# A change to a kernel

A Trainium2 kernel in Tile. Each change is traced through the code before it is run; then its result is given, and at the end why.

## The inputs

From the reference program:

~~~python
D_MODEL = 1024
BATCH = 1
SEQ = 512
DEPTH = 2
DEC_BATCH = 8
DEC_SEQ = 4
PAST_LEN = 2048
PAGE_SIZE = 128
N_META = 16
N_A_LAYERS = DEPTH // 2
N_B_LAYERS = DEPTH - N_A_LAYERS
RW_HEAD = 64
RW_HEADS = D_MODEL // RW_HEAD
RW_DECAY_LORA = 64
RW_A_LORA = 64
RW_GATE_LORA = 128
GN_EPS = 64e-5
MLA_HEADS = D_MODEL // 128
QK_NOPE = 128
QK_ROPE = 64
V_HEAD = 128
KV_RANK = D_MODEL // 4
Q_RANK = 3 * D_MODEL // 8
ROPE_BASE = 10000.0
Q_BLOCK = 128
ATTN_SCALE = (QK_NOPE + QK_ROPE) ** -0.5
D_FF = 4 * D_MODEL
NORM_EPS = 1e-6
kernel_name = 'rwkv7_mla_yoco_decode_step'
~~~

The reference program's inputs, by name, type and shape:

~~~text
x_prompt: float32 [1, 512, 1024]
x_sample: float32 [8, 4, 1024]
state_wkv: float32 [1, 8, 16, 64, 64]
state_shift: float32 [1, 8, 1024]
cache_latent: float32 [160, 128, 256]
cache_krope: float32 [160, 128, 64]
page_table: int32 [8, 16]
meta_tokens: float32 [16, 1024]
rw_mu: float32 [1, 6, 1024]
rw_wr: float32 [1, 1024, 1024]
rw_wk: float32 [1, 1024, 1024]
rw_wv: float32 [1, 1024, 1024]
rw_wo: float32 [1, 1024, 1024]
rw_w0: float32 [1, 1024]
rw_w1: float32 [1, 1024, 64]
rw_w2: float32 [1, 64, 1024]
rw_a0: float32 [1, 1024]
rw_a1: float32 [1, 1024, 64]
rw_a2: float32 [1, 64, 1024]
rw_g1: float32 [1, 1024, 128]
rw_g2: float32 [1, 128, 1024]
rw_kk: float32 [1, 1024]
rw_ka: float32 [1, 1024]
rw_rk: float32 [1, 16, 64]
rw_lnx_g: float32 [1, 1024]
rw_lnx_b: float32 [1, 1024]
norm_mix: float32 [2, 1024]
norm_ffn: float32 [2, 1024]
ffn_up: float32 [2, 1024, 4096]
ffn_down: float32 [2, 4096, 1024]
kv_norm: float32 [1024]
w_dkv: float32 [1024, 256]
lat_norm: float32 [256]
w_kr: float32 [1024, 64]
w_uk: float32 [256, 8, 128]
w_uv: float32 [256, 8, 128]
w_dq: float32 [1, 1024, 384]
q_norm: float32 [1, 384]
w_uq: float32 [1, 384, 8, 192]
w_o_mla: float32 [1, 1024, 1024]
norm_final: float32 [1024]
~~~

## The kernel

This version passes the check below. Parts that the changes do not touch are left out, as marked.

~~~python
import math
from contextlib import ExitStack, contextmanager
import numpy as np
import concourse.bass as bass
import concourse.tile as tile
from concourse import mybir
F32 = mybir.dt.float32
F32R = mybir.dt.float32r
I32 = mybir.dt.int32
BF16 = mybir.dt.bfloat16
AF = mybir.ActivationFunctionType
ALU = mybir.AluOpType
AX = mybir.AxisListType
PSUM = bass.MemoryType.PSUM
DRAM = bass.MemoryType.DRAM
D = 1024
KT = 8
NMETA = 16
SEQ = 512
TP = SEQ + NMETA
DB = 8
DT = 4
TS = DB * DT
T = TP + TS
TH = T // 2
TA = 256
TPAD = 576
NCH = 9
C = 64
H = 16
NP = 8
NPAGE = 16
PAGE = 128
PAST = NPAGE * PAGE
NH = 8
RANK = 256
QR = 384
ROPE = 64
N1 = TP - NMETA + TS
N1H = N1 // 2
ATTN_SCALE = 192 ** -0.5
DECAY_C = math.exp(-0.5)
NORM_EPS = 1e-6
GN_EPS = 64e-5
VECS = ["mu0", "mu1", "mu2", "mu3", "mu4", "mu5", "w0", "a0", "kk", "ka", "rk", "lng", "lnb",
        "mix0", "mix1", "ffn0", "ffn1", "kvn", "fin"]
VI = {n: i for i, n in enumerate(VECS)}
def _fm(v):
    return np.ascontiguousarray(v.reshape(-1, 128).T)
def _wchunks(w, width=128):
    k, m = w.shape
    return w.reshape(k // 128, 128, m // width, width).transpose(2, 1, 0, 3).reshape(m // width, 128, -1)
# ... lines 53 to 66 left out
    same = (seq[:, None] == seq[None, :]) & (s[:, None] < 48) & (s[None, :] < 48)
# ... lines 68 to 78 left out
def _consts_mla():
# ... lines 80 to 82 left out
    pos = np.concatenate([np.arange(TP), np.tile(PAST + np.arange(DT), DB)]).astype(np.float32)
    ang = (pos[:, None] * inv[None, :]).astype(np.float32).astype(np.float64)
    c["cos"] = np.tile(np.cos(ang).T.astype(np.float32), (4, 1))
    c["sin"] = np.tile(np.sin(ang).T.astype(np.float32), (4, 1))
# ... lines 87 to 93 left out
def _masks_mla():
    q = np.arange(128)
    causal = np.where(q[None, :] <= q[:, None], 0.0, -1e30)
    own = np.zeros((2, 128, 32))
    for g in range(2):
        for r in range(128):
            b, t = 4 * g + r // 32, r % 4
            for k in range(32):
                own[g, r, k] = 0.0 if (k // 4 == b and k % 4 <= t) else -1e30
    m = np.concatenate([np.eye(128), causal, own[0], own[1]], 1)
    return m.astype(mybir.dt.np(BF16))
CONSTS = _consts()
COFF = {}
# ... lines 107 to 110 left out
CW = _o
def lay_out(a):
# ... lines 113 to 118 left out
    vec = [a["rw_mu"][0][m] for m in range(6)] + [a["rw_w0"][0], a["rw_a0"][0], a["rw_kk"][0], a["rw_ka"][0],
           a["rw_rk"][0].reshape(-1), a["rw_lnx_g"][0], a["rw_lnx_b"][0], a["norm_mix"][0], a["norm_mix"][1],
           a["norm_ffn"][0], a["norm_ffn"][1], a["kv_norm"], a["norm_final"]]
# ... lines 122 to 132 left out
    ch += f0
    pad = lambda c: np.concatenate([c, np.zeros(c.shape[:2] + (1024 - c.shape[2],), f)], 2)
    ch.append(_wchunks(a["w_dq"][0]))
    ch.append(_wchunks(a["w_dkv"]))
# ... lines 137 to 149 left out
    r["lorag"] = np.ascontiguousarray(_wchunks(a["rw_g2"][0]))
    st = a["state_wkv"][0].reshape(DB, NP, 2, 64, 64)
    r["state"] = np.ascontiguousarray(st.transpose(2, 4, 1, 0, 3)).reshape(128, NP, DB, 64)
    r["qng"] = _fm(a["q_norm"][0])
    r["latg"] = _fm(a["lat_norm"])
# ... lines 155 to 158 left out
    cl, ck = a["cache_latent"], a["cache_krope"]
    npg = cl.shape[0]
    lt = cl.reshape(npg, 64, 2, 2, 128).transpose(0, 4, 3, 2, 1).reshape(npg, 128, 256)
    kt = ck.reshape(npg, 64, 2, 64).transpose(0, 2, 3, 1).reshape(npg, 128, 64)
# ... lines 163 to 165 left out
    r["pt"] = np.ascontiguousarray(pt.reshape(1, -1))
    r["ptr"] = np.ascontiguousarray(np.repeat(pt.reshape(DB * NPAGE // 2, 2), 64, axis=1).T)
    r["g128"] = np.arange(128).astype(np.int32).reshape(128, 1)
    r["g64"] = (np.arange(128) % 64).astype(np.int32).reshape(128, 1)
    return r
OUT_SHAPES = {
    "o_shift": (128, KT, 9),
    "o_wkvp": (128, NP, 64),
    "o_wkvs": (128, NP, DB, 64),
    "o_lat": (128, 2, T),
    "o_kr": (64, T),
    "o_y": (128, KT, N1),
}
class Kern:
    NA, NB, NS, NM, NC = 21, 10, 9, 36, 22
    EARLY = 2
    wide = TPAD
    ORDER = ["B0 P C0 P D-1 A1 P E0 P"] * NP
    def __init__(self, tc, I, O):
        self.tc, self.nc, self.I, self.O = tc, tc.nc, I, O
        self.es = ExitStack()
        P = lambda **k: self.es.enter_context(tc.tile_pool(**k))
        self.cp = P(name="cp", bufs=1)
        self.wp = P(name="wp", bufs=2)
        self.ps = P(name="ps", bufs=2, space=PSUM)
        self.dr = P(name="dr", bufs=1, space=DRAM)
        self.xp = P(name="xp", bufs=1)
        self.wq, self.wi, self.pumps = [], 0, []
        r8 = lambda i: list(range(i, i + 8))
        up, dn = [r8(32), r8(40), r8(56), r8(72)], [r8(48), r8(64), r8(80), r8(88)]
        e = self.EARLY
        early = sum((up[q] + dn[q] for q in range(e)), [])
        late = up[e] + sum((up[q] + dn[q - 1] for q in range(e + 1, 4)), []) + dn[3]
        wo1 = list(range(28, 32))
        self.wseq = list(range(28)) + wo1 + early + wo1 + early + late
        self.wseq += range(96, I["wall"].shape[0])
        self.nw = len(self.wseq)
        self.npage = I["latT"].shape[0]
    def a(self, name, shape=None, dt=F32):
        return self.ap_.tile(shape or [128, self.wide], dt, tag="a", name=name)
    def b(self, name, shape):
        return self.bq_.tile(shape, F32, tag="b", name=name, bufs=self.nb)
    def s(self, name):
        return self.ap_.tile([128, 2, 64], F32, tag="s", name=name, bufs=self.NS)
    def ring(self, tag, name, shape, bufs, pool=None):
        return (pool or self.rp).tile(shape, F32, tag=tag, name=name, bufs=bufs)
    def f2(self, name, shape, dt=F32R):
        t = self.bq_.tile([shape[0], 2] + shape[1:], dt, tag="b", name=name, bufs=self.nb)
        return t[:, 0], t[:, 1]
    def q(self, st, name, shape):
        return self.a(name, shape) if st else self.ring("r", name, shape, NP)
    def xr(self, name, shape=None):
        return self.ring("x", name, shape or [128, TPAD], 2 * KT)
    def pt(self, p, name, shape=None):
        return self.a(name, shape)
    def keep(self, name, shape=None):
        return self.xp.tile(shape or [128, T], F32, tag="keep", name=name, bufs=KT)
    def c(self, name, shape=None, dt=F32):
        if self.cp_ is None:
            return self.a(name, shape, dt)
        return self.cp_.tile(shape or [128, self.wide], dt, tag="c", name=name)
    def pool(self, name, bufs=1, side=None):
        e = ExitStack()
        return e.enter_context(self.tc.tile_pool(name=name, bufs=bufs, side=side, reuse_waits="tile")), e
    def mm(self, n=TH):
        t = self.ps.tile([128, 1024], F32, tag="mm", name="mm", bufs=2)
        return t.rearrange("p (h n) -> p h n", n=512)[:, :, :n]
    def sm(self):
        return self.ps.tile([128, 512], F32, tag="sm", name="sm", bufs=4)
    def prefetch(self, keep=None):
        if self.wi >= self.nw:
            return
        nc, i = self.nc, self.wi
        self.wi += 1
        raw = self.wp.tile([128, 1024], F32, tag="raw", name=f"raw{i}", bufs=2)
        nc.sync.dma_start(raw, self.I["wall"][self.wseq[i]])
        tile = keep or (lambda n: self.wp.tile([128, 1024], F32R, tag=n, name=f"{n}{i}"))
        hi, lo = tile("whi"), tile("wlo")
        nc.scalar.copy(hi, raw)
        nc.vector.tensor_sub(lo, raw, hi.bitcast(F32))
        self.wq.append((hi, lo))
    def next_w(self, width=128, used=1024):
        while not self.wq:
            self.prefetch()
        hi, lo = self.wq.pop(0)
        self.prefetch()
        return tuple(t[:, :used].rearrange("p (k m) -> p k m", m=width) for t in (hi, lo))
    def mm3(self, v, w, xs, off, n, first=True, last=True):
        nc = self.nc
        wh, wl = w
        for k, (xh, xl) in enumerate(xs):
            for e, (wt, xt) in enumerate(((wh, xh), (wh, xl), (wl, xh))):
                for h in range(2):
                    nc.tensor.matmul(v[:, h, :], wt[:, k, :], xt[:, off + h * n: off + (h + 1) * n],
                                     start=(first and k == 0 and e == 0), stop=(last and k == len(xs) - 1 and e == 2))
    def pmul(self, out, a, b):
        self.nc.gpsimd.tensor_mul(out, a, b)
    def mmk(self, v, w, xs):
        wh, wl = w
        for k, (xh, xl) in enumerate(xs):
            for e, (wt, xt) in enumerate(((wh, xh), (wh, xl), (wl, xh))):
                self.nc.tensor.matmul(v, wt[:, k, :], xt, start=(k == 0 and e == 0), stop=(k == len(xs) - 1 and e == 2))
    def mmf(self, v, lhs, rhs, n, start=True, stop=True):
        for h in range(2):
            self.nc.tensor.matmul(v[:, h, :], lhs, rhs[:, h * n:(h + 1) * n], start=start, stop=stop)
    def vec(self, name, k):
        i = VI[name] * KT + k
        return self.vecs[:, i:i + 1]
    def vecall(self, name):
        return self.vecs[:, VI[name] * KT:(VI[name] + 1) * KT]
    def low(self):
        tc = self.tc
        @contextmanager
        def lane():
            old = tc.cur_priority
            tc.cur_priority = self.lane
            yield
            self.lane = tc.cur_priority
            tc.cur_priority = old
        return lane()
    def pump(self, n):
        while n > 0 and self.pumps:
            try:
                next(self.pumps[0])
                n -= 1
            except StopIteration:
                self.pumps.pop(0)
    def split(self, hi, lo, src, gain=None):
        nc = self.nc
        if gain is None:
            nc.scalar.copy(hi, src)
            nc.vector.tensor_sub(lo, src, hi.bitcast(F32))
        else:
            nc.scalar.activation(hi, src, AF.Copy, scale=gain)
            nc.vector.scalar_tensor_tensor(lo, src, gain, hi.bitcast(F32), ALU.mult, ALU.subtract)
    def rsqrt(self, out, psv, scale, bias, power=-0.5):
        nc = self.nc
        nc.scalar.activation(out.rearrange("p (h n) -> p h n", h=2), psv, AF.Ln, scale=scale, bias=bias)
        nc.scalar.activation(out, out, AF.Exp, scale=power)
    def setup(self):
        nc, cp, I = self.nc, self.cp, self.I
        nc.scalar.preload_act_table_set("natural_log_exp_and_others")
        self.vecs = cp.tile([128, len(VECS) * KT], F32, name="vecs")
        self.cst = cp.tile([128, CW], F32, name="cst")
# ... lines 310 to 318 left out
        self.eps = cp.tile([128, 3], F32, name="eps")
# ... lines 320 to 322 left out
        self.neg = cp.tile([128, 3 * KT], F32, name="neg")
# ... lines 324 to 326 left out
    def rwkv(self):
        nc, tc, I, O, dr = self.nc, self.tc, self.I, self.O, self.dr
        cst = self.k
        ident = cst["ident"]
        hv = lambda t: t[:, :T].rearrange("p (h n) -> p h n", n=TH)
        c9 = lambda t: t.rearrange("p (c n) -> p c n", n=64)
        halves = (slice(0, 64), slice(64, 128))
        W_D = dr.tile([NCH, 128, H, 128], F32, name="W_D")
        R_D = dr.tile([NCH, 128, NP, 64], F32, name="R_D")
        AK_D = dr.tile([NCH, 128, H, 64], F32, name="AK_D")
        V_D = dr.tile([NCH, 128, NP, 64], F32, name="V_D")
        VF_D = dr.tile([NP, 128, T], F32, name="VF_D")
        BV_D = dr.tile([NP, 128, T], F32, name="BV_D")
        A_D = dr.tile([2, 2, 4, 8, 64, 64], F32, name="A_D")
        At_D = dr.tile([2, 8, 64, 64], F32, name="At_D")
        X_D = [dr.tile([2, 2, 4, 8, 32, 32], F32, name=f"X_D{i}") for i in range(2)]
        XT_D = [dr.tile([2, 4, 8, 32, 32], F32, name=f"XT_D{i}") for i in range(2)]
        X16_D = dr.tile([3, 2, 8, 16, 16], F32, name="X16_D")
        LE = self.cp.tile([128, NP, 17], F32, name="LE")
# ... lines 346 to 354 left out
        def pair(name, k):
            return tuple(self.rp.tile([128, T], F32R, tag="x", name=f"{name}{i}{k}", bufs=2 * KT) for i in "hl")
        def mix(m, k, a=0, b=T, t=None):
            t = self.a(f"mx{m}_{k}") if t is None else t
            nc.vector.scalar_tensor_tensor(t[:, a:b], xx[k][:, a:b], self.vec(f"mu{m}", k), xn[k][:, a:b], ALU.mult, ALU.add)
            return t
        def mixs(m, k, hl, a=0, b=T, t=None):
            t = mix(m, k, a, b, t)
            self.split(hl[0][:, a:b], hl[1][:, a:b], t[:, a:b])
        xv = [pair("xv", k) for k in range(KT)]
        V = [self.a(f"V{p}") for p in range(NP)]
# ... lines 366 to 378 left out
        held = lambda n: self.bq_.tile([128, 1024], F32R, tag="b", name=n, bufs=self.nb)
# ... lines 380 to 382 left out
        def values(acc, w, k, i):
            xh, xl = xv[k]
            s = spans[i]
            for p in range(4):
                for e, (wt, xt) in enumerate(((w[0], xh), (w[0], xl), (w[1], xh))):
                    nc.tensor.matmul(acc[p][i], wt[:, k % 2, 128 * p:128 * p + 128], xt[:, s], start=(k == 0 and e == 0), stop=(k == KT - 1 and e == 2))
        def accs():
            acc = []
            for p in range(2):
                t = self.ps.tile([128, 1024], F32, tag="mm", name="mm", bufs=2)
                acc.append((t[:, 0:TA], t[:, 512:512 + T - TA]))
            return acc + [(self.sm()[:, :TA], self.sm()[:, :T - TA]) for p in range(2)]
        def leave(acc, half, i):
            for p in range(4):
                (nc.scalar.copy if p % 2 else nc.vector.tensor_copy)(V[4 * half + p][:, spans[i]], acc[p][i])
# ... lines 398 to 447 left out
        nc.scalar.activation(hv(hg), vg, AF.Exp, scale=-1.0)
# ... lines 449 to 470 left out
        xr, xk = [], []
# ... lines 472 to 475 left out
        for p in range(NP):
# ... lines 477 to 484 left out
            xk.append((self.xp.tile([128, T], F32R, tag="keep", name=f"xkh{p}", bufs=KT), self.a(f"xkl{p}", dt=F32R)))
            mixs(2, p, (xk[p][0], xk[p][1][:, :T]), t=self.a(f"mx2{p}"))
        def inverse(st):
            N = [self.q(st, f"N{st}{i}", [128, 16, 32]) for i in range(2)]
            X = self.b(f"X{st}", [128, 32, 32])
            nc.gpsimd.memset(X, 0.0)
            nc.gpsimd.memset(X.rearrange("p a b -> p (a b)")[:, 0:1024:33], 1.0)
            src = A_D[st].rearrange("q r c s t -> (q r c) s t")
            for i in range(2):
                for b in range(2):
                    nc.sync.dma_start(N[i][64 * b:64 * b + 64], src[:, 32 * b + 16 * i:32 * b + 16 * i + 16, 32 * b:32 * b + 32])
            yield
            for j in range(31):
                n = 31 - j
                tmp = self.a("itmp")[:, :(j + 1) * n].rearrange("p (a b) -> p a b", b=n)
                nr = N[j // 16][:, j % 16:j % 16 + 1, j + 1:32]
                nc.vector.tensor_mul(tmp, X[:, 0:j + 1, j:j + 1].to_broadcast([128, j + 1, n]), nr.to_broadcast([128, j + 1, n]))
                nc.vector.tensor_sub(X[:, 0:j + 1, j + 1:32], X[:, 0:j + 1, j + 1:32], tmp)
                yield
            nc.sync.dma_start(X_D[st].rearrange("b q r c s t -> (b q r c) s t"), X)
            XT = self.b(f"XT{st}", [128, 32, 32])[0:64]
            nc.vector.tensor_copy(XT, X[0:64].rearrange("p s t -> p t s"))
            nc.sync.dma_start(XT_D[st].rearrange("q r c s t -> (q r c) s t"), XT)
            yield
        def inverse_tail():
            t = self.a("N16")
            N = t[0:48, 0:256].rearrange("p (a b) -> p a b", b=16)
            t = self.a("X16")
            X = t[0:48, 0:256].rearrange("p (a b) -> p a b", b=16)
# ... lines 514 to 531 left out
        G = [dict() for _ in range(NP)]
        def sigm(rows, lw2, bias, out_bias, t):
            z = self.mm()
            for h in range(2):
                nc.tensor.matmul(z[:, h, :], lw2[rows], hw[rows, h * TH:(h + 1) * TH], start=True, stop=True)
            nc.scalar.activation(hv(t), z, AF.Exp, scale=-1.0, bias=bias)
            nc.gpsimd.memset(t[:, T:], 0.0)
            nc.scalar.activation(t[:, :T], t[:, :T], AF.Ln, bias=1.0)
            nc.scalar.activation(t[:, :T], t[:, :T], AF.Exp, scale=-1.0, bias=out_bias)
            return t
        def stage_a(p):
            g = G[p]
            lw2 = self.ring("lw", f"lw{p}", [128, 128], 2, self.ap_)
            nc.sync.dma_start(lw2, I["lora2"][p])
            lw, L = self.xr("lw"), self.xr("L")
            sigm(halves[0], lw2, self.neg[:, p:p + 1], self.eps[:, 2:3], lw)
            g["av"] = av = sigm(halves[1], lw2, self.neg[:, KT + p:KT + p + 1], 0.0, self.xr("av"))
            nc.vector.tensor_tensor_scan(L, cst["d0"], lw, 0.0, ALU.mult, ALU.add)
            nc.gpsimd.tensor_sub(lw, L, lw)
            g["lam"] = lam = self.xr("lam")
            nc.scalar.activation(lam, L, AF.Exp, scale=-1.0)
            nc.scalar.activation(L, L, AF.Exp)
            nc.scalar.activation(lw, lw, AF.Exp, scale=-1.0)
            g["ilam"], g["lamp"] = L, lw
            nc.gpsimd.tensor_copy(LE[:, p, 0:8], lam[:, 63:512:64])
            nc.gpsimd.tensor_copy(LE[:, p, 8:17], lam[:, TP - 1:T:DT])
            g["fac"] = fac = self.a("fac")
            nc.vector.tensor_scalar(fac, av, self.vec("ka", p), self.neg[:, 2 * KT + p:2 * KT + p + 1], ALU.mult, ALU.add)
        def stage_b(p):
            g = G[p]
            g["s0"] = s0 = self.a(f"s0_{p}", [128, DB, 64])
            nc.sync.dma_start(s0, I["state"][:, p])
            w = self.next_w()
            kv = self.mm()
            self.mm3(kv, w, xk, 0, TH)
            g["kkr"], g["ks"] = kkr, ks = self.xr(f"kkr{p}"), self.xr("ks")
            nc.gpsimd.memset(kkr[:, T:], 0.0)
            nc.gpsimd.memset(ks[:, T:], 0.0)
            nc.scalar.activation(hv(kkr), kv, AF.Copy, scale=self.vec("kk", p))
            nc.vector.tensor_mul(hv(ks), kv, hv(g["fac"]))
            g["sq"] = sq = g["fac"]
            nc.scalar.square(sq[:, :T], kkr[:, :T])
        def headsum(src):
            z = self.mm()
            self.mmf(z, cst["bd"], src, TH)
            return z
        def stage_c1(p):
            g = G[p]
            z = headsum(g["sq"])
            nrm = self.a("nrm")
            nc.scalar.activation(hv(nrm), z, AF.Ln)
            nc.scalar.activation(nrm[:, :T], nrm[:, :T], AF.Exp, scale=-0.5)
            nc.vector.scalar_tensor_tensor(g["kkr"][:, :T], nrm[:, :T], 1e12, g["kkr"][:, :T], ALU.min, ALU.mult)
        def stage_c2(p):
            g = G[p]
            kkr, ks, av, rs = g["kkr"], g["ks"], g["av"], rr[p]
            g["AK"] = AK = self.b(f"AK{p}", [128, NCH, 2, 64])
            g["QR"] = QR = self.b(f"QR{p}", [128, NCH, 2, 64])
            nc.vector.tensor_mul(QR[:, :, 0, :], c9(kkr), c9(g["lamp"]))
            nc.vector.tensor_mul(av, av, kkr)
            il = c9(g["ilam"])
            for h2, hs in enumerate(halves):
                nc.vector.tensor_mul(AK[hs, :, h2, :], c9(av)[hs], il[hs])
                self.pmul(AK[hs, :, 1 - h2, :], c9(ks)[hs], il[hs])
            nc.vector.tensor_mul(QR[:, :, 1, :], c9(rs), c9(g["lam"]))
            nc.sync.dma_start(R_D[:, :, p, :].rearrange("c k t -> k c t"), QR[:, :, 1, :])
            nc.vector.scalar_tensor_tensor(rs[:, :T], rs[:, :T], self.vec("rk", p), ks[:, :T], ALU.mult, ALU.mult)
            vv = g["av"]
            nc.sync.dma_start(vv[:, :T], VF_D[p])
            z = headsum(rs)
            nc.vector.tensor_mul(hv(vv), z, hv(vv))
            nc.gpsimd.dma_start(BV_D[p], vv[:, :T])
            rr[p] = None
        def stage_d(p):
            g = G[p]
            AK, QR = g["AK"], g["QR"]
            for c0, cn in ((0, 4), (4, 4), (8, 1)):
                sc = self.b(f"sc{p}_{c0}", [128, 4, 2, 128])[:, :cn] if cn > 1 else self.a(f"sc{p}_{c0}", [128, 1, 2, 128])
                m = cst["mask"] if c0 < 8 else cst["maskt"]
                qs = [self.sm(), self.sm()]
                for c in range(cn):
                    for h2, hs in enumerate(halves):
                        nc.tensor.matmul(qs[h2][:, c * 128:(c + 1) * 128], AK[hs, c0 + c].rearrange("p a n -> p (a n)"),
                                         QR[hs, c0 + c].rearrange("p a n -> p (a n)"), start=True, stop=True)
                for h2, hs in enumerate(halves):
                    nc.vector.tensor_mul(sc[:, :, h2, :], qs[h2][:, :cn * 128].rearrange("p (a n) -> p a n", n=128),
                                         m.unsqueeze(1).to_broadcast([128, cn, 128]))
                    if c0 < 8:
                        nc.sync.dma_start(A_D[p // 4, h2, p % 4, c0:c0 + cn].rearrange("c s t -> s c t"), sc[hs, :, h2, 0:64])
                    else:
                        nc.sync.dma_start(At_D[h2, p], sc[hs, 0, h2, 0:64])
                    nc.scalar.copy(sc[hs, :, h2, 0:64], QR[hs, c0:c0 + cn, 0, :])
                nc.gpsimd.dma_start(W_D[c0:c0 + cn, :, 2 * p:2 * p + 2, :].rearrange("c s h t -> s c (h t)"),
                                    sc.rearrange("p c h t -> p c (h t)"))
            ak8 = AK[:, 0:8].rearrange("p c a n -> p c (a n)")
            self.pmul(ak8, ak8, LE[:, p, 0:8].unsqueeze(2).to_broadcast([128, 8, 128]))
            stage_s(p)
            akt = self.b(f"akt{p}", [128, NCH, 128])
            for w in range(3):
                q = self.sm()
                for c in range(3):
                    nc.tensor.transpose(q[:, c * 128:(c + 1) * 128], AK[:, 3 * w + c].rearrange("p a n -> p (a n)"), ident)
                nc.scalar.copy(akt[:, 3 * w:3 * w + 3, :], q[:, :384].rearrange("p (c n) -> p c n", n=128))
            nc.sync.dma_start(AK_D[:, :, 2 * p:2 * p + 2, :].rearrange("c s h k -> s c (h k)"), akt)
            G[p] = None
        TT = [None, None]
        Of = {}
        ch, gate = [[None] * 9, [None] * 9], {}
        def merge(st):
            if st:
                TT[st] = ts = [self.ring("r", f"TT1{i}", [128, 8, 64], NP) for i in range(4)]
            else:
                bt = [self.b(f"TT0{i}", [128, 2, 8, 64]) for i in range(2)]
                TT[st] = ts = [bt[i // 2][:, i % 2] for i in range(4)]
            n12 = [self.q(st, f"n12_{st}{i}", [128, 2, 8, 32]) for i in range(2)]
            xt = [self.q(st, f"xt_{st}{i}", [128, 2, 8, 32]) for i in range(2)]
            rc = lambda v: v.rearrange("r c s t -> s (r c) t")
            ac = lambda v: v.rearrange("p r c t -> p (r c) t")
            for i in range(2):
                for par in range(2):
                    o = 64 * par
                    nc.sync.dma_start(ac(n12[i][o:o + 32]), rc(A_D[st, par, 2 * i:2 * i + 2, :, 0:32, 32:64]))
                    nc.sync.dma_start(ac(xt[i][o:o + 32]), rc(XT_D[st][par, 2 * i:2 * i + 2]))
            for i in range(4):
                for o in (0, 64):
                    nc.gpsimd.memset(ts[i][o + 32:o + 64, :, 0:32], 0.0)
                    for b in range(2):
                        bs = slice(32 * b, 32 * b + 32)
                        nc.sync.dma_start(ts[i][o + 32 * b:o + 32 * b + 32, :, bs], X_D[st][b, o // 64, i].rearrange("c s t -> s c t"))
            yield
            for i in range(2):
                n, x = ac(n12[i]), ac(xt[i])
                z = self.sm()
                for q in range(16):
                    for o in (0, 64):
                        nc.tensor.matmul(z[o + 32:o + 64, 32 * q:32 * q + 32], n[o:o + 32, q, :], x[o:o + 32, q, :], start=True, stop=True)
                zs = self.q(st, "zs", [128, 512])
                for o in (0, 64):
                    nc.scalar.mul(zs[o + 32:o + 64], z[o + 32:o + 64], -1.0)
                yield
                y = self.sm()
                for q in range(16):
                    for o in (0, 64):
                        nc.tensor.matmul(y[o:o + 32, 32 * q:32 * q + 32], zs[o + 32:o + 64, 32 * q:32 * q + 32], ts[2 * i + q // 8][o + 32:o + 64, q % 8, 32:64],
                                         start=True, stop=True)
                for r in range(2):
                    for o in (0, 64):
                        nc.vector.tensor_copy(ts[2 * i + r][o:o + 32, :, 32:64], y[o:o + 32, 256 * r:256 * r + 256].rearrange("p (a b) -> p a b", b=32))
                yield
        def pk(q, n):
            return q[:, 0:64 * n].rearrange("p (a n) -> p a n", n=64)
        def load_chunk(st, c):
            d = ch[st][c] = {"S": [None, None]}
            ps = slice(4 * st, 4 * st + 4)
            if c < 8:
                d["W"] = tuple(self.xr(f"W{st}_{c}{i}", [128, 4, 128]) for i in range(2))
                d["V"] = v = self.xr(f"SUV{st}_{c}", [128, 4, 2, 64])
                d["AK"] = self.xr(f"AKc{st}_{c}", [128, 8, 64])
                d["R"] = self.ring("r", f"R{st}_{c}", [128, 4, 64], NP)
            else:
                d["W"] = tuple(self.a(f"Wt{st}{i}", [128, 4, 128]) for i in range(2))
                d["V"] = v = self.a(f"SUVt{st}", [128, 4, 2, 64])
                d["AK"] = self.a(f"AKt{st}", [128, 8, 64])
                d["R"] = self.a(f"Rt{st}", [128, 4, 64])
            for i in range(2):
                gate[st, c] = nc.sync.dma_start(d["W"][i], W_D[c, :, 8 * st + 4 * i:8 * st + 4 * i + 4, :])
            nc.sync.dma_start(v[64:128, :, 0, :], V_D[c, 64:128, ps, :])
            nc.sync.dma_start(v[0:64, :, 1, :], V_D[c, 0:64, ps, :])
            nc.sync.dma_start(d["AK"], AK_D[c, :, 8 * st:8 * st + 8, :])
            nc.sync.dma_start(d["R"], R_D[c, :, ps, :])
        def together(*gens):
            gens = list(gens)
            while gens:
                for t in list(gens):
                    for _ in range(t[1]):
                        try:
                            next(t[0])
                        except StopIteration:
                            gens.remove(t)
                            break
        def solve(W, V, T_of, prs):
# ... lines 713 to 716 left out
            for i, pr, par in heads:
                nc.tensor.matmul(q[halves[par], i * 64:i * 64 + 64], W[pr // 2][:, 2 * (pr % 2) + par, 0:64], V[:, pr, par, :], start=True, stop=True)
            rb = self.s("rb")
            nc.scalar.copy(rb, pk(q, n))
            yield
            q = self.sm()
            for i, pr, par in heads:
                nc.tensor.matmul(q[halves[par], i * 64:i * 64 + 64], T_of(pr)[halves[par]], rb[halves[par], i, :], start=True, stop=True)
            nc.vector.tensor_scalar_mul(V[halves[0], vs, 0, :], pk(q, n)[halves[0]], -1.0)
            nc.scalar.mul(V[halves[1], vs, 1, :], pk(q, n)[halves[1]], -1.0)
            yield
            return heads, vs
        def chunk(st, c, hf):
            d = ch[st][c]
            W, V, AK, R = (d[k] for k in ("W", "V", "AK", "R"))
# ... lines 732 to 734 left out
            for i, pr, par in heads:
                nc.tensor.matmul(q[halves[par], i * 64:i * 64 + 64], AK[:, 2 * pr + par, :], V[:, pr, par, :], start=True, stop=True)
            SL = self.s("SL")
            p0 = 4 * st + 2 * hf
# ... lines 739 to 743 left out
                    nc.vector.tensor_add(nxt["V"][hs, vs, par, :], pk(q, 2)[hs], SL[hs])
# ... lines 745 to 755 left out
        def chunks(st):
            load_chunk(st, 0)
            load_chunk(st, 1)
            d = ch[st][0]
            for hf in range(2):
                d["S"][hf] = self.s("Sp")
                nc.gpsimd.memset(d["S"][hf], 0.0)
            for par in range(2):
                nc.gpsimd.memset(d["V"][halves[par], :, par, :], 0.0)
            yield
            for c in range(8):
                if c % 4 == 0:
                    for p, t in zip((4 * st, 4 * st + 2), self.f2(f"Of{st}_{c}", [128, 2, TA if c == 0 else T - TA], F32)):
                        Of[p, 64 * c] = t
                live = [chunk(st, c, 0), chunk(st, c, 1)]
                while live:
                    for g in list(live):
                        try:
                            next(g)
                        except StopIteration:
                            live.remove(g)
                    yield
                if c + 2 < 9:
                    load_chunk(st, c + 2)
                if c < 7:
                    ch[st][c] = None
        SQ = self.a("SQ", [128, NP, 2, TS])
        def stage_s(p):
            s0, QR = G[p]["s0"], G[p]["QR"]
            q = self.sm()
            qv = q[:, 0:2 * TS].rearrange("p (m t) -> p m t", t=TS)
            for b in range(DB):
                bs = slice(DT * b, DT * b + DT)
                for hs in halves:
                    nc.tensor.matmul(qv[hs, :, bs], s0[hs, b, :], QR[hs, 8, :, NMETA + DT * b:NMETA + DT * b + DT], start=True, stop=True)
            nc.scalar.copy(SQ[:, p], qv)
        def tail(st):
# ... lines 793 to 795 left out
            QR = self.a("QRt", [128, 4, 2, NMETA])
            RS = self.a("RS", [128, 4, 48])
# ... lines 798 to 810 left out
            for pr, par in heads:
                hs = halves[par]
                nc.tensor.matmul(qv[hs, pr], Sp[pr // 2][hs, pr % 2, :], QR[hs, pr], start=True, stop=True)
            for par in range(2):
                hs = halves[par]
                for i in range(2):
                    nc.vector.tensor_copy(wv[i][hs, :, par, 0:NMETA], qv[hs, 2 * i:2 * i + 2, 0, :])
# ... lines 818 to 828 left out
            for pr, par in heads:
                hs = halves[par]
                o = q[hs, pr * 64:pr * 64 + 48]
                nc.tensor.matmul(o, V[:, pr, par, :], W[pr // 2][:, 2 * (pr % 2) + par, 64:112], start=True, stop=False)
                nc.tensor.matmul(o, ident[hs, 64 * par:64 * par + 64], RS[hs, pr, 0:48], start=False, stop=True)
            for i in range(2):
                nc.scalar.copy(Of[4 * st + 2 * i, TA][:, :, 512 - TA:T - TA], pk(q, 4)[:, 2 * i:2 * i + 2, 0:48])
            yield
        def states(st):
            d = ch[st][8]
            V, AK, Sp = d["V"], d["AK"], d["S"]
            for pr in range(4):
                p = 4 * st + pr
                qa, qb = self.sm(), self.sm()
                s0 = self.a("s0", [128, DB, 64])
                nc.sync.dma_start(s0, I["state"][:, p])
                for par in range(2):
                    hs = halves[par]
                    uvm = self.a("uvm", [128, 9, 64])
                    self.pmul(uvm, V[:, pr, par:par + 1, :].to_broadcast([128, 9, 64]), cst["seqm"].unsqueeze(2).to_broadcast([128, 9, 64]))
                    um = uvm.rearrange("p a b -> p (a b)")
                    nc.tensor.matmul(qb[hs, 0:512], AK[:, 2 * pr + par, :], um[:, 64:576], start=True, stop=True)
                    nc.tensor.matmul(qa[hs, 0:64], AK[:, 2 * pr + par, :], um[:, 0:64], start=True, stop=True)
                Sn = self.a("Sn", [128, 9, 64])
                nc.vector.tensor_add(Sn[:, 0, :], qa[:, 0:64], Sp[pr // 2][:, pr % 2, :])
                nc.vector.tensor_add(Sn[:, 1:9, :], qb.rearrange("p (b n) -> p b n", n=64), s0)
                self.pmul(Sn, Sn, LE[:, p, 8:17].unsqueeze(2).to_broadcast([128, 9, 64]))
                nc.gpsimd.dma_start(O["o_wkvp"][:, p, :], Sn[:, 0, :])
                nc.gpsimd.dma_start(O["o_wkvs"][:, p], Sn[:, 1:9, :])
                yield
        self.lane = tc.cur_priority + 20000
        c0 = chunks(0)
        NPUMP = [0, 0, 0, 0, 4, 4, 4, 4]
        stages = dict(A=stage_a, B=stage_b, C=stage_c1, E=stage_c2, D=stage_d)
        stage_a(0)
        for p in range(NP):
            for o in self.ORDER[p].split():
                if o == "P":
                    self.pump(NPUMP[p])
                    continue
                i = p + int(o[1:])
                if 0 <= i < NP - (o[0] == "D"):
                    stages[o[0]](i)
                    if o[0] == "D" and i == 3:
                        inv0 = inverse(0)
                        next(inv0)
                        self.pumps += [inv0, merge(0)]
        self.pump(99)
        stage_d(NP - 1)
        oo, x = {}, []
        self.x = x
        def out(p, a, b):
            n = b - a
            both = range(2)
            gt = lambda c: tc.issue_after(gate[p // 4, c].ins)
            bv = [self.a(f"bv{p + i}_{a}") for i in both]
            for i in both:
                with gt(2 if a == 0 else 5):
                    nc.sync.dma_start(bv[i][:, :n], BV_D[p + i, :, a:b])
            sh = [128, 2, n]
            cen, sq = self.a("cen", sh), self.a("sqo", sh)
            v = self.mm(n)
            for i in both:
                nc.tensor.matmul(v[:, i, :], cst["bd"], Of[p, a][:, i, :], start=True, stop=True)
            for i in both:
                nc.vector.scalar_tensor_tensor(cen[:, i, :], v[:, i, :], -1.0 / 64, Of[p, a][:, i, :], ALU.mult, ALU.add)
            nc.scalar.square(sq, cen)
            yield
            v = self.mm(n)
            for i in both:
                nc.tensor.matmul(v[:, i, :], cst["bd"], sq[:, i, :], start=True, stop=True)
            nc.scalar.activation(sq, v, AF.Ln, scale=1.0 / 64, bias=self.eps[:, 1:2])
            nc.scalar.activation(sq, sq, AF.Exp, scale=-0.5)
            for i in both:
                nc.vector.scalar_tensor_tensor(cen[:, i, :], cen[:, i, :], self.vec("lng", p + i), sq[:, i, :], ALU.mult, ALU.mult)
                nc.vector.scalar_tensor_tensor(cen[:, i, :], cen[:, i, :], self.vec("lnb", p + i), bv[i][:, :n], ALU.add, ALU.add)
            yield
            v = self.mm(n)
            for i in both:
                lg2 = self.ring("lw", f"lg{p + i}_{a}", [128, 128], 2, self.ap_)
                nc.sync.dma_start(lg2, I["lorag"][p + i])
                nc.tensor.matmul(v[:, i, :], lg2, hg[:, a:b], start=True, stop=True)
            nc.vector.tensor_mul(cen, v, cen)
            f2 = self.f2(f"oo{p}_{a}", [128, 2, n])
            for i in both:
                o = f2[i]
                self.split(o[:, 0], o[:, 1], cen[:, i, :])
                oo[p + i, a] = o
            yield
        def wo0():
            for j in range(4):
                w = self.next_w(256)
                for i in range(2):
                    m = 2 * j + i
                    t = self.keep(f"x{m}")
                    with tc.issue_after(gate[1, 1].ins):
                        nc.sync.dma_start(t[:, :T], I["x"][:, m, :])
# ... lines 926 to 935 left out
        self.rs = self.xp.tile([128, T], F32, name="rs")
# ... lines 937 to 959 left out
        FA, FB, FC = 0, 1, 1
        def run(*gens):
            for g in gens:
                yield from g
        SEG = ((0, TA), (TA, T))
# ... lines 965 to 972 left out
        for _ in range(FA):
            next(f)
        live = run(inv, merge(1))
        for i, _ in enumerate(live):
# ... lines 977 to 979 left out
        for _ in it:
            pass
        c1 = chunks(1)
        for _ in range(21):
# ... lines 984 to 986 left out
        for _ in f:
# ... lines 988 to 992 left out
        def last():
            yield from tail(1)
            together((out(4, TA, T), 1), (out(6, TA, T), 1), (fa, 1))
            yield
            yield from states(1)
        together((last(), 1), (fa, 1))
        for _ in wo1(TA, T):
            pass
        rsk.close()
    def begin(self, off, names):
        self.pst = dict(off=off, names=names, acc=None, out={n: [] for n in names})
# ... lines 1004 to 1020 left out
    def stat(self, power):
        s = self.pst
        n = (T - s["off"]) // 2
        v = self.mm(n)
        self.mmf(v, self.k["ones"], s["acc"], n)
        r = self.a("rstd")
        self.rsqrt(r[:, :2 * n], v, 1.0 / D, self.eps[:, 0:1], power)
        return r
    def stat_seg(self, a, b):
        n = b - a
        nc, v = self.nc, self.mm(n)
        nc.tensor.matmul(v[:, 0, :], self.k["ones"], self.acc[:, a:b], start=True, stop=True)
        nc.scalar.activation(self.rs[:, a:b], v[:, 0, :], AF.Ln, scale=1.0 / D, bias=self.eps[:, 0:1])
        nc.scalar.activation(self.rs[:, a:b], self.rs[:, a:b], AF.Exp, scale=-1.0)
# ... lines 1035 to 1064 left out
    def ffn(self, l, off, nxt):
# ... lines 1066 to 1068 left out
        hv = lambda t: t[:, :n2].rearrange("p (h n) -> p h n", n=n)
        SEG = ((0, TA), (TA, T)) if l == 0 else ((off, off + n), (off + n, T))
# ... lines 1071 to 1102 left out
        def down(hid, last):
            for m in range(KT):
                w = self.next_w()
                v = self.mm(n)
                self.mm3(v, w, hid, 0, n)
                t = self.c("fd")
                nc.vector.tensor_mul(hv(t), v, hv(rs[0]))
                nc.vector.tensor_add(x[m][:, off:T], x[m][:, off:T], t[:, :n2])
                if last:
                    self.post(m)
# ... lines 1113 to 1125 left out
    def mla(self):
        nc, tc, I, O, x = self.nc, self.tc, self.I, self.O, self.x
        ident = self.k["ident"]
        mp = self.mp
        mk = mp.tile([128, 320], BF16, name="mk")
        nc.sync.dma_start(mk, I["maskm"])
        idb, causal = mk[:, 0:128], mk[:, 128:256]
        sml = mp.tile([128, 8], F32, name="sml")
# ... lines 1134 to 1136 left out
        ptt = mp.tile([1, DB * NPAGE], I32, name="ptt")
        nc.sync.dma_start(ptt, I["pt"])
        idx = mp.tile([128, DB * NPAGE // 2 + 1], I32, name="idx")
# ... lines 1140 to 1144 left out
        pidx = mp.tile([128, DB * NPAGE + 1], I32, name="pidx")
# ... lines 1146 to 1153 left out
        rot = mp.tile([128, 128], F32, name="rot")
        nc.sync.dma_start(rot, I["constm"][:, 2 * T:])
        def hv(t, n, off=0):
            return t[:, off:off + 2 * n].rearrange("p (h n) -> p h n", n=n)
        def rope(dst, src, off, n):
            v = self.mm(n)
            self.mmf(v, rot, src, n)
            t = self.c("rt")
            nc.vector.tensor_mul(hv(t, n), v, hv(sin, n, off))
            nc.vector.tensor_mul(dst[:, :2 * n], src[:, :2 * n], cos[:, off:off + 2 * n])
            nc.vector.tensor_add(dst[:, :2 * n], dst[:, :2 * n], t[:, :2 * n])
# ... lines 1165 to 1178 left out
        xq, xk = self.pst["out"]["mix1"], self.pst["out"]["kvn"]
# ... lines 1180 to 1210 left out
        def latents():
            rl = rms(lat, TH, RANK)
            for m in range(2):
                nc.vector.scalar_tensor_tensor(lat[m][:, :T], lat[m][:, :T], latg[:, m:m + 1], rl[:, :T], ALU.mult, ALU.mult)
                nc.gpsimd.dma_start(O["o_lat"][:, m, :], lat[m][:, :T])
                hi, lo = self.a(f"lath{m}", dt=F32R), self.a(f"latl{m}", dt=F32R)
                self.split(hi[:, :TP], lo[:, :TP], lat[m][:, :TP])
                ls.append((hi, lo))
# ... lines 1219 to 1243 left out
        def page(name):
            return mp.tile([128, 2, 320], F32, tag="page", name=name, bufs=16)
        def half_k(t):
            return t.rearrange("p a b -> p (a b)")[:, 0:512]
        qlT = mp.tile([128, 2, DB, 32], F32, name="qlT")
# ... lines 1249 to 1259 left out
        qrs = mp.tile([128, 2, DB, 32], F32, name="qrs")
# ... lines 1261 to 1265 left out
        latS = mp.tile([32, RANK], F32, name="latS")
# ... lines 1267 to 1270 left out
        olT = mp.tile([128, 2, 2, 128], F32, name="olT")
        KB = [(0, 16)] + [(16 + 128 * i, 128) for i in range(4)]
        kn, V, oo = [], [], [None] * NH
# ... lines 1274 to 1277 left out
        Vm = [mp.tile([80, 256], F32R, name=f"Vm{i}") for i in range(2)]
        Pm = [mp.tile([80, SEQ], F32R, name=f"Pm{i}") for i in range(2)]
# ... lines 1280 to 1314 left out
        def value_block(o, wh, wl, b):
            k0, kw = KB[b]
            for k in range(2):
                lh, ll = ls[k]
                for e, (w, l) in enumerate(((wh, lh), (wh, ll), (wl, lh))):
                    nc.tensor.matmul(o, l[:, k0:k0 + kw], w[:, 2 + k, :], start=(k == 0 and e == 0), stop=(k == 1 and e == 2))
        sp = mp
        def scores(h, i):
# ... lines 1323 to 1325 left out
            pt = self.ps.tile([128, 1024], F32, tag="mm", name="mm", bufs=2)
# ... lines 1327 to 1340 left out
            st = sp.tile([128, 2], F32, tag="pst", name="pst", bufs=6)
# ... lines 1342 to 1347 left out
        def prompt_weights():
            t1, t2, t3 = self.a("PT1", [128, SEQ]), self.a("PT2", [128, SEQ]), self.a("PT3", [128, 256])
            return [None, t1, t2[:, 0:384], t3, t2[:, 384:512]]
# ... lines 1351 to 1364 left out
        def values(h, PT):
            q = self.sm()
            for b in range(5):
                q0 = 128 * (b - 1) if b > 0 else 0
                nc.tensor.matmul(q[:, q0:], V[h // 2][b][:, 128 * (h % 2):128 * (h % 2) + 128], PT[b] if b else Pm[h % 2], start=(b == 0), stop=(b == 4))
            oo[h] = oh, ol = self.a("oh", dt=F32R), self.a("ol", dt=F32R)
            self.split(oh[:, 0:SEQ], ol[:, 0:SEQ], q)
            kn[h] = qs_[h] = rs_[h] = None
# ... lines 1373 to 1388 left out
        def pages():
            page_load()
            return ready.pop(0)
        def sample_group(g):
            sc = []
            mx = sp.tile([128, 8], F32, tag="mx", name="mx", bufs=2)
            sm_ = sp.tile([128, 8], F32, tag="smm", name="smm", bufs=2)
# ... lines 1396 to 1417 left out
            new = sp.tile([128, 32], F32, tag="new", name="new", bufs=2)
# ... lines 1419 to 1427 left out
            PT = []
# ... lines 1429 to 1437 left out
            ptn = sp.tile([32, 128], F32, tag="ptn", name="ptn", bufs=2)
# ... lines 1439 to 1457 left out
            os_ = sp.tile([128, RANK], F32, tag="os", name="os", bufs=2)
# ... lines 1459 to 1464 left out
        def heads():
            late, done = [], []
            for h in range(NH):
                PT = prompt_weights()
# ... lines 1469 to 1484 left out
        AHEAD = 2
# ... lines 1486 to 1523 left out
    def final(self):
        nc, x = self.nc, self.x
        rstd = self.stat(-0.5)
        for k in range(KT):
            y = self.c("y")
            nc.vector.scalar_tensor_tensor(y[:, :N1], x[k][:, NMETA:T], self.vec("fin", k), rstd[:, :N1], ALU.mult, ALU.mult)
            nc.sync.dma_start(self.O["o_y"][:, k, :], y[:, :N1])
# ... lines 1531 to 1548 left out
def collect(r):
    y = r["o_y"].transpose(1, 0, 2).reshape(D, N1).T
    sh = r["o_shift"].transpose(1, 0, 2).reshape(D, 9).T
    lat = r["o_lat"].transpose(1, 0, 2).reshape(RANK, T).T
    kr = r["o_kr"].T
    c = np.ascontiguousarray
    return (c(y[:SEQ])[None], c(y[SEQ:]).reshape(DB, DT, D),
            c(r["o_wkvp"].reshape(2, 64, NP, 64).transpose(2, 0, 3, 1)).reshape(1, 1, H, 64, 64), c(sh[0])[None, None],
            c(lat[:TP])[None], c(kr[:TP])[None],
            c(r["o_wkvs"].reshape(2, 64, NP, DB, 64).transpose(3, 2, 0, 4, 1)).reshape(1, DB, H, 64, 64), c(sh[1:])[None],
            c(lat[TP:]).reshape(DB, DT, RANK), c(kr[TP:]).reshape(DB, DT, ROPE))
def kernel(**inputs):
    import concourse.bacc as bacc
    from concourse.bass_utils import run_bass_kernel_spmd
    arrays = lay_out({k: np.asarray(v) for k, v in inputs.items()})
    nc = bacc.Bacc("TRN2", target_bir_lowering=False, num_devices=1)
    I = {n: nc.dram_tensor(n, a.shape, mybir.dt.from_np(a.dtype), kind="ExternalInput").ap() for n, a in arrays.items()}
    O = {n: nc.dram_tensor(n, s, F32, kind="ExternalOutput").ap() for n, s in OUT_SHAPES.items()}
    with tile.TileContext(nc) as tc:
        Kern(tc, I, O).run()
    r = run_bass_kernel_spmd(nc, [arrays], core_ids=[0])
    return collect(r.results[0])
~~~

## The check

Each version is built for the chip and then run in the instruction-level simulator with its race detector on. The run must end, and the outputs must be finite and agree with the reference within bounds. A version can fail by a data race, a semaphore race, a deadlock, NaN or inf, wrong values, a read of memory that it has not written, or a refusal by the build. The simulator fills memory that was never written with NaN and refuses most reads of bytes that still belong to an earlier tile. Tile gives a tile its slot at its first write; tiles of one tag take their slots in the order in which the code first writes them, while other ready work may be reordered; a deadlock over slots is found when the kernel is built.

## Change 1, to the kernel above

~~~diff
--- before.py
+++ after.py
@@ -178,9 +178,11 @@
 }
 class Kern:
     NA, NB, NS, NM, NC = 21, 10, 9, 36, 22
-    EARLY = 2
+    EARLY, C0 = 2, 0
     wide = TPAD
-    ORDER = ["B0 P C0 P D-1 A1 P E0 P"] * NP
+    FRONT = "K0 A0 K1 X0 K2"
+    ORDER = ["B0 C0 A1 P E0 P X1 K3 P D-1 P"] * NP
+    NPUMP = [0, 0, 0, 0, 4, 4, 4, 4]
     def __init__(self, tc, I, O):
         self.tc, self.nc, self.I, self.O = tc, tc.nc, I, O
         self.es = ExitStack()
@@ -219,7 +221,7 @@
     def pt(self, p, name, shape=None):
         return self.a(name, shape)
     def keep(self, name, shape=None):
-        return self.xp.tile(shape or [128, T], F32, tag="keep", name=name, bufs=KT)
+        return self.xp.tile(shape or [128, TPAD], F32, tag="keep", name=name, bufs=KT)
     def c(self, name, shape=None, dt=F32):
         if self.cp_ is None:
             return self.a(name, shape, dt)
@@ -543,32 +545,38 @@
             g = G[p]
             lw2 = self.ring("lw", f"lw{p}", [128, 128], 2, self.ap_)
             nc.sync.dma_start(lw2, I["lora2"][p])
-            lw, L = self.xr("lw"), self.xr("L")
+            lw, L = self.a("lw"), self.a("L")
             sigm(halves[0], lw2, self.neg[:, p:p + 1], self.eps[:, 2:3], lw)
-            g["av"] = av = sigm(halves[1], lw2, self.neg[:, KT + p:KT + p + 1], 0.0, self.xr("av"))
+            g["av"] = av = sigm(halves[1], lw2, self.neg[:, KT + p:KT + p + 1], 0.0, self.a("av"))
             nc.vector.tensor_tensor_scan(L, cst["d0"], lw, 0.0, ALU.mult, ALU.add)
             nc.gpsimd.tensor_sub(lw, L, lw)
-            g["lam"] = lam = self.xr("lam")
+            g["L"], g["lw"] = L, lw
+        def stage_x(p):
+            g = G[p]
+            L, lw, av = g["L"], g["lw"], g["av"]
+            g["lam"] = lam = self.a("lam")
             nc.scalar.activation(lam, L, AF.Exp, scale=-1.0)
             nc.scalar.activation(L, L, AF.Exp)
             nc.scalar.activation(lw, lw, AF.Exp, scale=-1.0)
             g["ilam"], g["lamp"] = L, lw
             nc.gpsimd.tensor_copy(LE[:, p, 0:8], lam[:, 63:512:64])
             nc.gpsimd.tensor_copy(LE[:, p, 8:17], lam[:, TP - 1:T:DT])
-            g["fac"] = fac = self.a("fac")
+            g["fac"] = fac = self.xr("fac")
             nc.vector.tensor_scalar(fac, av, self.vec("ka", p), self.neg[:, 2 * KT + p:2 * KT + p + 1], ALU.mult, ALU.add)
+        def stage_k(p):
+            w = self.next_w()
+            v = self.mm()
+            self.mm3(v, w, xk, 0, TH)
+            G[p]["K"] = k = self.xr(f"k{p}")
+            nc.gpsimd.memset(k[:, T:], 0.0)
+            nc.scalar.copy(hv(k), v)
         def stage_b(p):
             g = G[p]
-            g["s0"] = s0 = self.a(f"s0_{p}", [128, DB, 64])
+            g["s0"] = s0 = self.xr(f"s0_{p}", [128, DB, 64])
             nc.sync.dma_start(s0, I["state"][:, p])
-            w = self.next_w()
-            kv = self.mm()
-            self.mm3(kv, w, xk, 0, TH)
-            g["kkr"], g["ks"] = kkr, ks = self.xr(f"kkr{p}"), self.xr("ks")
-            nc.gpsimd.memset(kkr[:, T:], 0.0)
-            nc.gpsimd.memset(ks[:, T:], 0.0)
-            nc.scalar.activation(hv(kkr), kv, AF.Copy, scale=self.vec("kk", p))
-            nc.vector.tensor_mul(hv(ks), kv, hv(g["fac"]))
+            g["kkr"], g["ks"] = kkr, ks = self.xr(f"kkr{p}"), g["K"]
+            nc.scalar.activation(kkr, ks, AF.Copy, scale=self.vec("kk", p))
+            nc.vector.tensor_mul(ks[:, :T], ks[:, :T], g["fac"][:, :T])
             g["sq"] = sq = g["fac"]
             nc.scalar.square(sq[:, :T], kkr[:, :T])
         def headsum(src):
@@ -578,7 +586,7 @@
         def stage_c1(p):
             g = G[p]
             z = headsum(g["sq"])
-            nrm = self.a("nrm")
+            nrm = self.xr("nrm")
             nc.scalar.activation(hv(nrm), z, AF.Ln)
             nc.scalar.activation(nrm[:, :T], nrm[:, :T], AF.Exp, scale=-0.5)
             nc.vector.scalar_tensor_tensor(g["kkr"][:, :T], nrm[:, :T], 1e12, g["kkr"][:, :T], ALU.min, ALU.mult)
@@ -621,7 +629,7 @@
                     else:
                         nc.sync.dma_start(At_D[h2, p], sc[hs, 0, h2, 0:64])
                     nc.scalar.copy(sc[hs, :, h2, 0:64], QR[hs, c0:c0 + cn, 0, :])
-                nc.gpsimd.dma_start(W_D[c0:c0 + cn, :, 2 * p:2 * p + 2, :].rearrange("c s h t -> s c (h t)"),
+                nc.scalar.dma_start(W_D[c0:c0 + cn, :, 2 * p:2 * p + 2, :].rearrange("c s h t -> s c (h t)"),
                                     sc.rearrange("p c h t -> p c (h t)"))
             ak8 = AK[:, 0:8].rearrange("p c a n -> p c (a n)")
             self.pmul(ak8, ak8, LE[:, p, 0:8].unsqueeze(2).to_broadcast([128, 8, 128]))
@@ -684,9 +692,10 @@
             d = ch[st][c] = {"S": [None, None]}
             ps = slice(4 * st, 4 * st + 4)
             if c < 8:
-                d["W"] = tuple(self.xr(f"W{st}_{c}{i}", [128, 4, 128]) for i in range(2))
-                d["V"] = v = self.xr(f"SUV{st}_{c}", [128, 4, 2, 64])
-                d["AK"] = self.xr(f"AKc{st}_{c}", [128, 8, 64])
+                ring = self.xr if st else self.keep
+                d["W"] = tuple(ring(f"W{st}_{c}{i}", [128, 4, 128]) for i in range(2))
+                d["V"] = v = ring(f"SUV{st}_{c}", [128, 4, 2, 64])
+                d["AK"] = ring(f"AKc{st}_{c}", [128, 8, 64])
                 d["R"] = self.ring("r", f"R{st}_{c}", [128, 4, 64], NP)
             else:
                 d["W"] = tuple(self.a(f"Wt{st}{i}", [128, 4, 128]) for i in range(2))
@@ -858,13 +867,13 @@
                 yield
         self.lane = tc.cur_priority + 20000
         c0 = chunks(0)
-        NPUMP = [0, 0, 0, 0, 4, 4, 4, 4]
-        stages = dict(A=stage_a, B=stage_b, C=stage_c1, E=stage_c2, D=stage_d)
-        stage_a(0)
+        stages = dict(A=stage_a, B=stage_b, C=stage_c1, E=stage_c2, D=stage_d, K=stage_k, X=stage_x)
+        for o in self.FRONT.split():
+            stages[o[0]](int(o[1:]))
         for p in range(NP):
             for o in self.ORDER[p].split():
                 if o == "P":
-                    self.pump(NPUMP[p])
+                    self.pump(self.NPUMP[p])
                     continue
                 i = p + int(o[1:])
                 if 0 <= i < NP - (o[0] == "D"):
@@ -872,9 +881,9 @@
                     if o[0] == "D" and i == 3:
                         inv0 = inverse(0)
                         next(inv0)
-                        self.pumps += [inv0, merge(0)]
+                        self.pumps += [inv0, merge(0)] + [c0] * self.C0
+        stage_d(NP - 1)
         self.pump(99)
-        stage_d(NP - 1)
         oo, x = {}, []
         self.x = x
         def out(p, a, b):
~~~

### Trace

1. The diff in order.
   - Class constants: `C0 = 0`, `FRONT`, a new `ORDER`, and `NPUMP` moved to the class.
   - `keep` default shape goes from [128, 560] to [128, 576]; tag "keep", 8 slots in `xp`.
   - `stage_a`: `lw`, `L`, `av` move from tag "x" to tag "a". The second half becomes `stage_x`, with `lam` in "a" and `fac` in "x".
   - `stage_k`: new; matmul, pad memset and copy into an "x" tile.
   - `stage_b`: `s0` moves to "x"; `ks` becomes the K tile; `kkr` is computed from it.
   - `stage_c1`: `nrm` moves to "x".
   - `stage_d`: the `W_D` store moves from the gpsimd queue to the scalar queue.
   - `load_chunk`: for `st == 0`, W, V and AK come from "keep" instead of "x".
   - Driver: `FRONT` loop, pumps list, and `stage_d(NP - 1)` before `pump(99)`.

2. Does every stage find its inputs? FRONT gives K0, A0, K1, X0, K2. Trip p=0 runs B0, C0, A1, E0, X1, K3, and D-1 is skipped because i=-1. B0 reads `g["K"]` (K0) and `g["fac"]` (X0). Trip p=4 runs B4 (K4 from trip 1, X4 from trip 3), C4, A5, E4, X5, K7, D3. Trip p=7 runs B7, C7, E7, D6; A8, X8 and K10 fail `0 <= i < NP`. `stage_d(7)` follows. Each of K0 to K7 runs once and in ascending order, so the eight `next_w()` calls meet the same eight weights as the old B0 to B7. No pump printed calls `next_w` in between. Names close.

3. Who writes the pad columns 560 to 575? Formerly `kkr[:, T:]` and `ks[:, T:]` were memset. Now `nc.gpsimd.memset(k[:, T:], 0.0)` and `nc.scalar.copy(hv(k), v)` cover all 576 columns of K. `nc.scalar.activation(kkr, ks, AF.Copy, ...)` reads the full K, giving zeros in the pad. `ks[:, :T]` is multiplied in place after that, and leaves the zero pad. The read by `kkr` precedes the in-place write in code order, and Tile tracks the write-after-read between the two engines. `lw` and `av` get their pad from `sigm`. `lam`, `L` and `fac` are written over the whole width. In `stage_c2`, `c9(ks)`, `c9(kkr)` and `c9(av)` therefore read only written bytes. `self.a` must be 576 wide: `wide = TPAD`, and the earlier `fac = self.a("fac")` already took a 576-wide result.

4. Is `sq` sound? It aliases `fac`, whose last other read is the `ks` product just before `nc.scalar.square(sq[:, :T], ...)`. `headsum` reads columns 0 to 559 only. Values equal the old ones: scaling an fp32 copy of PSUM is the same arithmetic as scaling PSUM. Closed.

5. Does "a" run out (NA = 21)? Through K7, eight `xkl` tiles live; `hg`, `hw` and `SQ` are charged one each, though the tag of the first two is on lines left out. Trip p holds `lw, L, av, lam` of p (4), then A1 adds three: 8+3+7 = 18. E0 ends the four of p, X1 adds one `lam`: 15. D-1 adds one tail `sc`: 16. `itmp` starts with inverse(0) after D3 in trip 4, when K7 has already been issued, so the `xkl` tiles can go. No tile waits on a release that code order places behind it. Without the unseen lines the count is not exact, but three slots remain at the peak.

6. Does "x" run out (16)? After FRONT: k0, k1, k2, fac0. Trip 0 adds s0_0, kkr0, nrm: 7. E0 ends k0 and kkr0; C0 ended nrm and fac0. X1 and K3 add fac1, k3: k1, k2, k3, fac1, s0_0. Trip 1 adds s0_1, kkr1, nrm: 8, and D0 frees s0_0 through `stage_s`. A middle trip peaks near 8. The earlier `pair` tiles of the tag are read by the value and receptance matmuls placed ahead of FRONT. Closed.

7. Does "b" run out (NB = 10), now that E of p precedes D of p-1? Live at D: AK and QR of two indices (4), `sc` at least 1, or `akt` 1. From trip 4, X of inverse(0) adds 1, then XT, then two TT0 tiles. A hard hold of 4+2+1 = 7, or 4+2+2 = 8 with two `sc`, is below 10. At `pump(99)`, D7 has finished with its AK and QR. The old order held one pair fewer, but the new one still fits.

8. Does "keep" deadlock? The eight slots hold `xkh`, last read by K7 in trip 4. `load_chunk(0, 0)` and `load_chunk(0, 1)` take 4+4 = 8 slots; with `C0 = 0` the generator is not in the pumps, so this comes after the loop. Middle: both halves of chunk 3 finish before `load_chunk(st, 5)` takes the four tiles of chunk 3, while chunk 4 holds the other four. `nxt["V"]` is the next chunk's tile, already loaded. Last: c=6 loads chunk 8 into "a"; c=7 loads nothing.

9. Could `x{m}` in `wo0` collide with this? `wo0` uses `gate[1, 1]`, written only by `load_chunk(1, 1)`; the first trip of `chunks(1)` makes it, and `c1` is created after `for _ in it`. The exact contents of `it` are left out. What is printed of `tail` and `states` works on chunk 8 and its "a" tiles, so chunk 7's keep tiles need not outlive c=7. If the first x tiles were coded earlier, `gate[1, 1]` would be missing. Closed on the printed lines.

10. Shapes: W, V and AK are 512 floats, within 576. `x{m}` is loaded through `t[:, :T]`, and the printed readers stop at T. Growth is 8 × 64 = 512 bytes per partition; the total cannot be formed from the printed lines.

11. Is the scalar-queue store legal? Source `sc` and `W_D` are both fp32, with no accumulation or transpose; the Trainium skill's DMA page ties only cast and accumulate to the gpsimd path and allows plain copies on ACT. It issues 128 × 4 runs of 1 KiB, far below the descriptor limit of an engine. The neighbours on ACT are the `nc.scalar.copy` calls that write `sc`; ACT order does not prove completion, but Tile adds the semaphore for `sc`, and for `W_D` before the later `load_chunk` reads.

12. Does inverse(0) read its `A_D[0]` complete? It is created inside `o[0] == "D" and i == 3`, after D0 to D3 have run. Moving `stage_d(7)` ahead of `pump(99)` writes `A_D[1]` and `At_D`, which inverse(0) and merge(0) do not touch. PSUM tags are unchanged; `stage_k` takes one "mm" tile and lets it go after its copy. Its 280-column halves lie in separate banks.

13. No fault stands. The riskiest new access is the "keep" ring for `chunks(0)`, 8 slots for exactly two chunks. It is closed by `load_chunk(st, c + 2)` running only after both halves of chunk c, with K7 long past. The residual doubt is space and the slot counts that rest on lines left out. The forecast is a pass.

Verdict before the run: it passes the check (chance of passing: 80 in 100).

### Result

The version passed the check.

## Why change 1 passed

A near version deadlocked:

~~~text
DeadlockException: Deadlock detected!
Tile lw3_2188 (needed by I-2189, InstDMACopy from kernel.py::547) is waiting for a slot of tag 'lw' of pool 'ap' (bufs=2); all of that tag's slots are held by lw1_1870, lw2_1987.
Tile fac_1797 (needed by I-1798, InstTensorScalarPtr from kernel.py::565) is waiting for a slot of tag 'keep' of pool 'xp' (bufs=8); all of that tag's slots are held by xkh0_1038, xkh1_1125, xkh2_1212, xkh3_1299, xkh4_1386, xkh5_1473, xkh6_1560, xkh7_1647.
Tile whi21_2035 (needed by I-2037, InstTensorCopy from kernel.py::246) is waiting for a slot of tag 'whi' of pool 'wp' (bufs=2); all of that tag's slots are held by whi19_1801, whi20_1918.
[cut]
~~~

From that version to this one:

~~~diff
--- before.py
+++ after.py
@@ -562,5 +562,5 @@
             nc.gpsimd.tensor_copy(LE[:, p, 0:8], lam[:, 63:512:64])
             nc.gpsimd.tensor_copy(LE[:, p, 8:17], lam[:, TP - 1:T:DT])
-            g["fac"] = fac = self.keep("fac")
+            g["fac"] = fac = self.xr("fac")
             nc.vector.tensor_scalar(fac, av, self.vec("ka", p), self.neg[:, 2 * KT + p:2 * KT + p + 1], ALU.mult, ALU.add)
         def stage_k(p):
@@ -573,7 +573,7 @@
         def stage_b(p):
             g = G[p]
-            g["s0"] = s0 = self.keep(f"s0_{p}", [128, DB, 64])
+            g["s0"] = s0 = self.xr(f"s0_{p}", [128, DB, 64])
             nc.sync.dma_start(s0, I["state"][:, p])
-            g["kkr"], g["ks"] = kkr, ks = self.keep(f"kkr{p}"), g["K"]
+            g["kkr"], g["ks"] = kkr, ks = self.xr(f"kkr{p}"), g["K"]
             nc.scalar.activation(kkr, ks, AF.Copy, scale=self.vec("kk", p))
             nc.vector.tensor_mul(ks[:, :T], ks[:, :T], g["fac"][:, :T])
@@ -587,5 +587,5 @@
             g = G[p]
             z = headsum(g["sq"])
-            nrm = self.keep("nrm")
+            nrm = self.xr("nrm")
             nc.scalar.activation(hv(nrm), z, AF.Ln)
             nc.scalar.activation(nrm[:, :T], nrm[:, :T], AF.Exp, scale=-0.5)
@@ -693,7 +693,8 @@
             ps = slice(4 * st, 4 * st + 4)
             if c < 8:
-                d["W"] = tuple(self.xr(f"W{st}_{c}{i}", [128, 4, 128]) for i in range(2))
-                d["V"] = v = self.xr(f"SUV{st}_{c}", [128, 4, 2, 64])
-                d["AK"] = self.xr(f"AKc{st}_{c}", [128, 8, 64])
+                ring = self.xr if st else self.keep
+                d["W"] = tuple(ring(f"W{st}_{c}{i}", [128, 4, 128]) for i in range(2))
+                d["V"] = v = ring(f"SUV{st}_{c}", [128, 4, 2, 64])
+                d["AK"] = ring(f"AKc{st}_{c}", [128, 8, 64])
                 d["R"] = self.ring("r", f"R{st}_{c}", [128, 4, 64], NP)
             else:
~~~

The easiest place to break is the "keep" ring. Its eight slots hold `xkh0` to `xkh7` until the last `stage_k`, and K7 is coded in trip 4. A tile that has to be written before K7 can run must therefore stay out of "keep". This version does that with `fac = self.xr("fac")`, and `s0`, `kkr` and `nrm` take `self.xr` too. "x" has 16 slots, and these tiles with the K tiles reach about 8. The chunk loads that do use "keep" for `st == 0` come after the loop, because `C0 = 0` keeps `c0` out of the pumps.

The near version took the four from `self.keep`. Its message names the pair: `fac_1797` waits for a slot of tag 'keep', all held by `xkh0_1038` to `xkh7_1647`. Those slots end only at K7. The way back is cut from the message. Likely `headsum(g["sq"])` of C0 needs `fac` and stands ahead of A1 and K3 for the "mm" slots; that leaves `lw1` and `lw2` held and `whi21` waiting.

The deciding rule, from the message and the stated slot order, is that a tile cannot wait on holders whose last reader itself has to wait for that tile.

The trace in hindsight. The forecast was right. Steps 6 and 8 decided it: step 6 counts the moved tiles in "x" to about 8 of 16, and step 8 shows the chunk loads reaching "keep" only after K7. Step 5 (which tag `hg` and `hw` use), step 9 (what `it` and `wo0` hold) and step 10 (no space total) rested partly on left-out lines. The pass settles for the build the slot counts of "a", "b" and "x" and the space. It settles nothing about a chip run, which is not run.

To carry over. When tiles move between rings, list what holds the target ring's slots, find the last reader of each holder, and check that no tile for which that reader itself has to wait goes into the ring while it is full.
